# A change to a kernel

A Trainium2 kernel in raw Bass. Each change is traced through the code before it is run; then its result is given, and at the end why.

## The inputs

From the reference program:

~~~python
D_MODEL = 1024
BATCH = 1
SEQ = 2048
DEPTH = 1
DEC_BATCH = 1
DEC_SEQ = 256
PAST_LEN = 128
D_MIX = D_MODEL
D_HYENA = D_MIX // 2
HYENA_GROUPS = 8
HYENA_ORDER = 2
SHORT_CONV = 3
FILTER_BANDS = 16
FILTER_EMB = 1 + 2 * FILTER_BANDS
FILTER_HIDDEN = 64
N_DIR = 2
DECAY_MIN = -math.log(1e-2) / 1.5
DECAY_MAX = -math.log(1e-2) / 0.3
DECAY_SHIFT = 0.05
N_HEADS = 8
QK_NOPE = 64
QK_ROPE = 32
QK_HEAD = QK_NOPE + QK_ROPE
V_HEAD = 64
D_ATTN = N_HEADS * V_HEAD
Q_LORA = 256
KV_LORA = 128
ROPE_THETA = 10000.0
Q_BLOCK = 128
N_EXPERTS = 16
EC_CAPACITY = 2
D_EXPERT = 512
EPS = 1e-6
COL_HYENA = (HYENA_ORDER + 1) * D_HYENA
COL_Q = COL_HYENA + Q_LORA
COL_KV = COL_Q + KV_LORA
D_IN = COL_KV + QK_ROPE
kernel_name = "hymba_hyena_mla_ec_encoder"
~~~

The reference program's inputs, by name, type and shape:

~~~text
x_prompt: float32 [1, 2048, 1024]
x_sample: float32 [1, 256, 1024]
attn_norm: float32 [1, 1024]
w_in: float32 [1, 1024, 1952]
conv_w: float32 [1, 3, 1536]
conv_b: float32 [1, 1536]
filt_w1: float32 [1, 33, 64]
filt_b1: float32 [1, 64]
filt_w2: float32 [1, 64, 64]
filt_b2: float32 [1, 64]
filt_w3: float32 [1, 64, 2048]
filt_freq: float32 [1, 64]
filt_decay: float32 [1, 2, 2, 512]
hyena_bias: float32 [1, 2, 512]
q_a_norm: float32 [1, 256]
w_uq: float32 [1, 256, 768]
kv_a_norm: float32 [1, 128]
w_ukv: float32 [1, 128, 1024]
q_norm: float32 [1, 96]
k_norm: float32 [1, 96]
out_norm: float32 [1, 1024]
w_out: float32 [1, 1024, 1024]
mlp_norm: float32 [1, 1024]
w_router: float32 [1, 1024, 16]
w_gate: float32 [1, 16, 1024, 512]
w_up: float32 [1, 16, 1024, 512]
w_down: float32 [1, 16, 512, 1024]
~~~

## The kernel

This version passes the check below. Parts that the changes do not touch are left out, as marked.

~~~python
import math
from contextlib import ExitStack
# ... lines 3 to 9 stand in the diff
P = 128
D = 1024
KD = D // P
GROUPS = (2048, 256)
T = sum(GROUPS)
NT = T // P
NTP = GROUPS[0] // P
DH = 512
CH = 3 * DH
QL, KVL, RD = 256, 128, 32
CM = QL + KVL + RD
NH, ND, QH, VH = 8, 64, 96, 64
E_N, FE = 16, 512
FEAT, FH = 33, 64
N2 = 64
EPS = 1e-6
U_OFF = (1, GROUPS[0] + 3)
U_ROWS = T + 4
CAPS = tuple(2 * n // E_N for n in GROUPS)
def dft_tables(L):
    N = 2 * L
    N1, T1 = N // N2, L // N2
    J = P // T1
    q = np.arange(N1)
    k1 = np.where(q == 1, N1 // 2, q // 2)
    imag = (q > 1) & (q % 2 == 1)
    t1 = np.arange(T1)
    ang = 2 * np.pi * np.outer(t1, k1) / N1
    fwd = np.where(imag, -np.sin(ang), np.cos(ang))
    inv = fwd.T * np.where(q > 1, 2.0, 1.0)[:, None] / N
    first = np.zeros((2, J, T1, J // 2, N1))
    last = np.zeros((2, J // 2, N1, J, T1))
    for h in range(2):
        for jj in range(J // 2):
            first[h, h * (J // 2) + jj, :, jj, :] = fwd
# ... lines 45 to 71 left out
    return (first.reshape(2, P, P).transpose(1, 0, 2), last.reshape(2, P, P).transpose(1, 0, 2), spec)
def token_order(L):
    T1 = L // N2
    J = P // T1
    i, j, t1 = np.meshgrid(np.arange(N2 // J), np.arange(J), np.arange(T1), indexing="ij")
    return (64 * t1 + i * J + j).reshape(-1)
def feature_tables(L):
    f = np.float32
# ... lines 80 to 86 left out
def tables():
    out = {}
    pos = np.concatenate([np.arange(L, dtype=np.float32) for L in GROUPS])
    inv = np.float32(10000.0) ** (-np.arange(0, RD, 2, dtype=np.float32) / np.float32(RD))
    ang = (pos[:, None] * inv).astype(np.float32)
    out["rope"] = np.concatenate([np.cos(ang), np.cos(ang), -np.sin(ang), np.sin(ang)], 1)
    out["eye"] = np.eye(P)
    for g, L in enumerate(GROUPS):
        out[f"first{g}"], out[f"last{g}"], out[f"spec{g}"] = dft_tables(L)
        out[f"feats{g}"], out[f"negt{g}"], mask = feature_tables(L)
        out[f"mask{g}"] = np.broadcast_to(mask, (FH, L))
    return {"tab_" + k: np.ascontiguousarray(v, dtype=np.float32) for k, v in out.items()}
def in_pairs(eng, n, step):
    step(0, 0)
    step(1, 1)
    if n > 2:
        with eng.Fori(1, n // 2) as i:
# ... lines 104 to 111 left out
    def sem(name):
        TAKEN.append(nc.alloc_semaphore(prefix + name))
        return TAKEN[-1]
# ... lines 115 to 119 left out
def project(nc, io):
    with ExitStack() as ctx:
        def sb(name, shape, dt=F32):
            return ctx.enter_context(nc.sbuf_tensor(name, shape, dt))
        sem = semaphores(nc, ctx, "")
# ... lines 125 to 127 left out
        zero = sb("pj_zero", [4, CH])
# ... lines 129 to 157 left out
        def _(sp):
# ... lines 159 to 162 left out
            def load(t, b, src, again=False):
                if again:
                    sp.wait_ge(normed, t - 1)
                sp.dma_start(x[:, b, :], src).then_inc(x_in[b], 16)
            def store(t, b, row):
                sp.wait_ge(u_moved, 4 * t + 4)
                sp.dma_start(io["U"][bass.ds(row, P), :], u[:, b, 0:CH]).then_inc(u_out[b], 16)
                sp.dma_start(io["C"][rows(t), :], u[:, b, CH:]).then_inc(u_out[b], 16)
# ... lines 171 to 183 left out
        def _(pool):
            pool.memset(zero[:, :], 0.0).then_inc(zeroed, 1)
# ... lines 186 to 189 left out
            for n, r in enumerate(edges):
                pool.dma_start(io["U"][r:r + 1, :], zero[n:n + 1, :]).then_inc(pads, 16)
            def root(t, b):
# ... lines 193 to 195 left out
                pool.tensor_tensor(mse[:, b:b + 1], ms[:, b:b + 1], eps[:, 0:1], ALU.add).then_inc(with_eps, 1)
# ... lines 197 to 253 left out
        def _(dve):
            def norm(t, b):
# ... lines 256 to 258 left out
                dve.tensor_scalar(xn[:, b, :], x[:, b, :], rstd[:, b:b + 1], None, ALU.mult).then_inc(normed, 1)
# ... lines 260 to 267 left out
            for k in range(KD):
                dve.tensor_scalar(w[:, k, :], w[:, k, :], gain[:, k:k + 1], None, ALU.mult).then_inc(scaled, 1)
# ... lines 270 to 279 left out
def latent(nc, io):
    H2 = 2 * NH
    with ExitStack() as ctx:
        def sb(name, shape, dt=F32):
            return ctx.enter_context(nc.sbuf_tensor(name, shape, dt))
        sem = semaphores(nc, ctx, "lt_")
# ... lines 286 to 326 left out
        def _(sp):
# ... lines 328 to 330 left out
            sp.dma_start(gain[:, 0, :], io["q_norm"].to_broadcast([P, QH])).then_inc(wts, 16)
            sp.dma_start(gain[:, 1, :], io["k_norm"].to_broadcast([P, QH])).then_inc(wts, 16)
# ... lines 333 to 353 left out
        def _(pool):
# ... lines 355 to 357 left out
            def front(t, b):
# ... lines 359 to 361 left out
                pool.tensor_tensor(mse[:, b, :], ms[:, b, :], eps[:, 0:2], ALU.add).then_inc(with_eps, 1)
                pool.wait_ge(with_eps, t + 1)
                pool.tensor_tensor(rc[:, b, :], mse[:, b, :], mhalf[:, 0:2], ALU.pow).then_inc(have_rc, 1)
            def back(t, b):
                pool.wait_ge(summed, t + 1)
                pool.tensor_tensor(sse[:, :], ss[:, :], eps[:, :], ALU.add).then_inc(with_eps2, 1)
# ... lines 368 to 373 left out
        def _(act):
            def front(t, b):
# ... lines 376 to 380 left out
                act.activation(junk[:, :], c[:, b, 0:QL], ACT.Square, scale=QL ** -0.5,
                               accum_out=ms[:, b, 0:1]).then_inc(squared, 1)
                act.wait_ge(squared, 2 * t + 1)
                act.activation(junk[:, 0:KVL], c[:, b, QL:QL + KVL], ACT.Square, scale=KVL ** -0.5,
# ... lines 385 to 394 left out
                act.activation(qk[:, b, 0:NH, :], pQ[:, 0:NH * QH].rearrange("p (h d) -> p h d", h=NH),
                               ACT.Copy).then_inc(q_moved, 1)
                act.wait_ge(made, 2 * t + 2)
                act.activation(qk[:, b, NH:, 0:ND], pK[:, :, 0:ND], ACT.Copy).then_inc(k_moved, 1)
# ... lines 399 to 404 left out
                act.activation(sq[:, :, :], qk[:, b, :, :], ACT.Square, scale=QH ** -0.5).then_inc(heads_sq, 1)
            def back(t, b):
# ... lines 407 to 413 left out
                for n in range(4):
                    act.wait_ge(heads_turned, 4 * t + n + 1)
                    act.activation(hT[:, b, 4 * n:4 * n + 4, :], pH[n % 2][0:QH, :, :], ACT.Copy).then_inc(hT_ready, 1)
                act.wait_ge(hT_ready, 4 * t + 4)
                act.dma_start(io["QK"][:, :, rows(t)].rearrange("h d t -> d h t"), hT[:, b, :, :]).then_inc(out_done[b], 16)
                act.dma_start(io["V"][rows(t), :, :], v[:, b, :, :]).then_inc(out_done[b], 16)
# ... lines 420 to 423 left out
        def _(pe):
            pe.wait_ge(wts, WTS)
            pe.wait_ge(scaled, 3)
            def front(t, b):
# ... lines 428 to 436 left out
                for n0, n1 in ((0, 512), (512, NH * QH)):
# ... lines 438 to 446 left out
            def back(t, b):
                pe.wait_ge(roped, t + 1)
                for n in range(4):
                    if not (isinstance(t, int) and t == 0 and n < 2):
                        pe.wait_ge(hT_ready, 4 * t + n - 1)
                    for m in range(4):
                        last = pe.transpose(pH[n % 2][0:QH, m, :], qk[:, b, 4 * n + m, :], eye[:, :])
# ... lines 454 to 456 left out
        def _(dve):
            dve.wait_ge(wts, WTS)
            for k in range(2):
                dve.tensor_scalar(wq[:, k, :], wq[:, k, :], qan[:, k:k + 1], None, ALU.mult).then_inc(scaled, 1)
            dve.tensor_scalar(wkv[:, :], wkv[:, :], kvan[:, 0:1], None, ALU.mult).then_inc(scaled, 1)
            def front(t, b):
                dve.wait_ge(have_rc, t + 1)
                if not early(t):
                    dve.wait_ge(turned, t - 1)
                dve.tensor_scalar(cn[:, b, 0:QL], c[:, b, 0:QL], rc[:, b, 0:1], None, ALU.mult).then_inc(c_normed, 1)
                dve.tensor_scalar(cn[:, b, QL:], c[:, b, QL:QL + KVL], rc[:, b, 1:2], None, ALU.mult).then_inc(c_normed, 1)
                if not early(t):
                    dve.wait_ge(heads_turned, 4 * t - 4)
                dve.tensor_copy(qk[:, b, NH:, ND:], c[:, b, QL + KVL:].unsqueeze(1).to_broadcast([P, NH, RD])
                                ).then_inc(rope_moved, 1)
            def back(t, b):
                x = qk[:, b, :, :]
                turn = x[:, :, ND:]
                half = RD // 2
                dve.wait_ge(heads_sq, t + 1)
                if not (isinstance(t, int) and t == 0):
                    dve.wait_ge(with_eps2, t)
                dve.tensor_reduce(ss[:, :], sq[:, :, :], AX.X, ALU.add).then_inc(summed, 1)
                dve.wait_ge(have_rh, t + 1)
                dve.tensor_tensor(x, x, rh[:, :].unsqueeze(2).to_broadcast([P, H2, QH]), ALU.mult).then_inc(chain, 1)
                dve.wait_ge(chain, 6 * t + 1)
                for g in range(2):
                    dve.tensor_tensor(x[:, NH * g:NH * g + NH, :], x[:, NH * g:NH * g + NH, :],
                                      gain[:, g, :].unsqueeze(1).to_broadcast([P, NH, QH]), ALU.mult).then_inc(chain, 1)
                dve.wait_ge(chain, 6 * t + 3)
                cos, nsin, sin = (rope[:, b, n0:n1].unsqueeze(1).to_broadcast([P, H2, n1 - n0])
                                  for n0, n1 in ((0, RD), (RD, RD + half), (RD + half, 2 * RD)))
                dve.tensor_tensor(ra[:, :, :], turn, cos, ALU.mult).then_inc(chain, 1)
                dve.tensor_tensor(rb[:, :, 0:half], turn[:, :, half:], nsin, ALU.mult).then_inc(chain, 1)
                dve.tensor_tensor(rb[:, :, half:], turn[:, :, 0:half], sin, ALU.mult).then_inc(chain, 1)
# ... lines 492 to 497 stand in the diff
def attend_group(nc, io, g):
    L = GROUPS[g]
    g0 = sum(GROUPS[:g])
# ... lines 501 to 514 stand in the diff
        def ps(name, shape):
# ... lines 516 to 542 stand in the diff
                head(0, 0, True)
                head(1, 1, True)
            with eng.Fori(int(peel), NH // 2 - 1) as i:
                head(2 * i, 0, True)
# ... lines 547 to 615 stand in the diff
            def scores(h, b, n):
# ... lines 617 to 705 stand in the diff
def hyena(nc, io):
    for g in range(2):
        hyena_group(nc, io, g)
        clear_semaphores(nc)
def hyena_group(nc, io, g):
    L = GROUPS[g]
    T1 = L // N2
    J = P // T1
    NI = N2 // J
    N1 = 2 * T1
    with ExitStack() as ctx:
        def sb(name, shape, dt=F32):
            return ctx.enter_context(nc.sbuf_tensor(f"hy{g}_{name}", shape, dt))
        s = {"g": g, "PARTS": J if J < 16 else 1, "L": L, "T1": T1, "J": J, "NI": NI, "N1": N1,
             "h2T": sb("h2T", [FH, L]), "h2M": sb("h2M", [FH, L]),
             "acc": sb("acc", [P, 2, DH]), "rn": sb("rn", [P, DH]),
             "z": sb("z", [P, 3 * NI, DH]),
             "first": sb("first", [P, 2, P]), "last": sb("last", [P, 2, P]), "ones": sb("ones", [P, P])}
        filter_features(nc, io, s)
        short_convolution(nc, io, s)
        for order in range(2):
            filter_first_stage(nc, io, s, order)
            signal_first_stage(nc, io, s, order)
            spectrum_products(nc, io, s, order)
            last_stage(nc, io, s, order)
def stage_rows(x, N1):
    return x[0:N2 * N1, :].rearrange("(t b r) c -> b t r c", b=N1 // 2, r=2)
def token_rows(x, s):
    return x.rearrange("(t i j) c -> i j t c", i=s["NI"], j=s["J"])
def copy_parts(eng, s, tile, dram, sem, store=False):
    a, b = dram.shape[0], dram.shape[1]
    n = 1 if a >= 16 else a
    for m in range(n):
        part, whole = (tile, dram) if n == 1 else (tile[m * b:(m + 1) * b, :], dram[m])
        eng.dma_start(*((whole, part) if store else (part, whole))).then_inc(sem, 16)
def filter_features(nc, io, s):
    g, L = s["g"], s["L"]
    C = min(512, L)
    with ExitStack() as ctx:
        def sb(name, shape):
            return ctx.enter_context(nc.sbuf_tensor(f"ff{g}_{name}", shape, F32))
        sem = semaphores(nc, ctx, f"ff{g}_")
# ... lines 748 to 758 left out
        def _(sp):
            for dst, src in ((feats, io[f"tab_feats{g}"]), (mask, io[f"tab_mask{g}"]), (w1, io["filt_w1"][0]),
                             (w2, io["filt_w2"][0]), (b1, io["filt_b1"]), (b2, io["filt_b2"]), (fr, io["filt_freq"]),
                             (s["first"], io[f"tab_first{g}"]), (s["last"], io[f"tab_last{g}"])):
# ... lines 763 to 774 left out
        def _(dve):
            dve.memset(s["ones"][:, :], 1.0)
            for n, (_, _, b, out) in enumerate(layers):
# ... lines 778 to 780 left out
                dve.tensor_scalar(arg[:, :], pA[:, :], b[:, 0:1], fr[:, 0:1], ALU.add, ALU.mult).then_inc(chain, 1)
                dve.wait_ge(chain, STEPS * n + 1)
                dve.tensor_scalar(turns[:, :], arg[:, :], 1 / (2 * math.pi), ROUND, ALU.mult, ALU.add).then_inc(chain, 1)
                dve.wait_ge(chain, STEPS * n + 2)
                dve.tensor_scalar(turns[:, :], turns[:, :], ROUND, None, ALU.subtract).then_inc(chain, 1)
                for m, part in enumerate(TWO_PI):
                    dve.wait_ge(chain, STEPS * n + 3 + m)
                    dve.scalar_tensor_tensor(arg[:, :], turns[:, :], -part, arg[:, :], ALU.mult, ALU.add).then_inc(chain, 1)
# ... lines 789 to 791 left out
            dve.tensor_tensor(s["h2M"][:, :], s["h2T"][:, :], mask[:, :], ALU.mult).then_inc(masked, 1)
# ... lines 793 to 798 left out
def short_convolution(nc, io, s):
    g, L, NI, J = s["g"], s["L"], s["NI"], s["J"]
    with ExitStack() as ctx:
        def sb(name, shape):
            return ctx.enter_context(nc.sbuf_tensor(f"sc{g}_{name}", shape, F32))
        sem = semaphores(nc, ctx, f"sc{g}_")
# ... lines 805 to 813 left out
        def _(sp):
            for m in range(3):
                sp.dma_start(taps[:, m, :], io["conv_w"][0, m:m + 1, :].to_broadcast([P, CH])).then_inc(wts, 16)
            sp.dma_start(taps[:, 3, :], io["conv_b"].to_broadcast([P, CH])).then_inc(wts, 16)
        def load(eng, i, b):
            for m in range(3):
                copy_parts(eng, s, u[:, b, m, :], shifted[m][i], u_in[b])
        def in_tiles(eng, step):
            if NI > 2:
                with eng.Fori(0, NI // 2 - 1) as i:
# ... lines 824 to 828 left out
        def _(act):
            load(act, 0, 0)
            load(act, 1, 1)
# ... lines 832 to 837 left out
        def _(pool):
            pool.wait_ge(wts, 64)
            def step(i, b, more):
                pool.wait_ge(u_in[b], PARTS * (24 * i - 24 * b + 48))
                pool.tensor_tensor(u[:, b, 0, :], u[:, b, 0, :], taps[:, 0, :], ALU.mult).then_inc(scaled_pool, 1)
            in_tiles(pool, step)
        @block.vector
        def _(dve):
            dve.wait_ge(wts, 64)
            def step(i, b, more):
                dve.wait_ge(u_in[b], PARTS * (24 * i - 24 * b + 48))
                for m in (1, 2):
                    dve.tensor_tensor(u[:, b, m, :], u[:, b, m, :], taps[:, m, :], ALU.mult).then_inc(scaled, 1)
                dve.wait_ge(scaled, 2 * i + 2)
                dve.tensor_tensor(u[:, b, 1, :], u[:, b, 1, :], taps[:, 3, :], ALU.add).then_inc(summed, 1)
                dve.wait_ge(summed, 4 * i + 1)
                dve.tensor_tensor(u[:, b, 1, :], u[:, b, 1, :], u[:, b, 2, :], ALU.add).then_inc(summed, 1)
                dve.wait_ge(summed, 4 * i + 2)
                dve.wait_ge(scaled_pool, i + 1)
                dve.tensor_tensor(u[:, b, 1, :], u[:, b, 1, :], u[:, b, 0, :], ALU.add).then_inc(summed, 1)
# ... lines 858 to 862 left out
def filter_first_stage(nc, io, s, order):
    g, L, NI, N1 = s["g"], s["L"], s["NI"], s["N1"]
    with ExitStack() as ctx:
        def sb(name, shape):
            return ctx.enter_context(nc.sbuf_tensor(f"fs{g}{order}_{name}", shape, F32))
        sem = semaphores(nc, ctx, f"fs{g}{order}_")
# ... lines 869 to 898 left out
        def pairs(eng, step, lag=None):
# ... lines 900 to 914 left out
        def _(sp):
            for d in range(2):
                at = (2 * d + order) * DH
                sp.dma_start(w3[:, d, :], io["filt_w3"][0, :, at:at + DH]).then_inc(wts, 16)
                sp.dma_start(decay[:, d, :], io["filt_decay"][0, d, order:order + 1, :].to_broadcast([P, DH])).then_inc(wts, 16)
            sp.dma_start(negt[:, :], io[f"tab_negt{g}"]).then_inc(wts, 16)
        @block.gpsimd
        def _(pool):
            def step(i, b):
# ... lines 924 to 926 left out
                pool.tensor_tensor(sd[:, b, 0, :], tap[:, b, 0, :], tap[:, b, 1, :], ALU.add).then_inc(mixed, 1)
                pool.tensor_tensor(sd[:, b, 1, :], tap[:, b, 0, :], tap[:, b, 1, :], ALU.subtract).then_inc(mixed, 1)
            pairs(pool, step)
        @block.scalar
        def _(act):
            act.wait_ge(wts, 80)
            def step(i, b):
# ... lines 934 to 938 left out
                for d in range(2):
                    act.activation(win[:, b, d, :], decay[:, d, :], ACT.Exp, scale=negt[:, bass.ds(i, 1)]).then_inc(windows, 1)
# ... lines 941 to 980 left out
        def _(dve):
# ... lines 982 to 992 left out
            def lag(i, b):
                dve.wait_ge(sized, i + 1)
                dve.wait_ge(summed, i)
                dve.tensor_tensor(s["acc"][:, :, :], s["acc"][:, :, :], size[:, b, :, :], ALU.add).then_inc(summed, 1)
            pairs(dve, step, lag)
            dve.wait_ge(total, 1)
            dve.reciprocal(s["rn"][:, :], pA[0][:, :]).then_inc(total, 1)
# ... lines 1000 to 1003 left out
        sem = semaphores(nc, ctx, f"sf{g}{order}_")
# ... lines 1005 to 1032 left out
def spectrum_products(nc, io, s, order):
    g, N1 = s["g"], s["N1"]
    NB = N1 // 2
    with ExitStack() as ctx:
        def sb(name, shape):
            return ctx.enter_context(nc.sbuf_tensor(f"sp{g}{order}_{name}", shape, F32))
        def ps(name):
            return ctx.enter_context(nc.psum_tensor(f"sp{g}{order}_{name}", [P, DH], F32))
        sem = semaphores(nc, ctx, f"sp{g}{order}_")
# ... lines 1042 to 1055 left out
        def load(eng, n, r):
            k1 = {0: NB, 1: 0}.get(n, n - 1) if isinstance(n, int) else n - 1
            pair = 0 if isinstance(n, int) and n < 2 else n - 1
            eng.dma_start(tab[r][:, :, :], io[f"tab_spec{g}"][k1]).then_inc(step_in[r], 16)
            eng.dma_start(rows_in[r][:, :, :], src[pair]).then_inc(step_in[r], 16)
# ... lines 1061 to 1125 left out
        def _(dve):
            def step(n, r, b):
                for m in range(2):
# ... lines 1129 to 1132 left out
                    dve.tensor_tensor(pk[:, b, m, :], kk[:, b, m, :], pX[b][:, :], ALU.mult).then_inc(multiplied, 1)
            over_steps(dve, step, lambda n, r, b: None)
def last_stage(nc, io, s, order):
    g, L, NI, J = s["g"], s["L"], s["NI"], s["J"]
    g0 = sum(GROUPS[:g])
    with ExitStack() as ctx:
        def sb(name, shape):
            return ctx.enter_context(nc.sbuf_tensor(f"ls{g}{order}_{name}", shape, F32))
        sem = semaphores(nc, ctx, f"ls{g}{order}_")
# ... lines 1142 to 1155 left out
        def load(eng, i, b):
            eng.dma_start(gin[:, b, :, :], io["G"][rows(i, 2 * P), :].rearrange("(h p) c -> p h c", h=2)
                          ).then_inc(g_in[b], 16)
# ... lines 1159 to 1166 left out
        def _(sp):
            sp.dma_start(bias[:, :], io["hyena_bias"][0, order:order + 1, :].to_broadcast([P, DH])).then_inc(wts, 16)
# ... lines 1169 to 1194 left out
        def _(pool):
            pool.wait_ge(wts, 16)
            def step(i, b):
                if not early(i):
                    pool.wait_ge(chain, 3 * i - 4)
                pool.tensor_tensor(zb[:, b, :], tile_of(0, i), bias[:, :], ALU.mult).then_inc(biased, 1)
            in_pairs(pool, NI, step)
        @block.vector
        def _(dve):
            def step(i, b):
                dve.wait_ge(y_made, i + 1)
                dve.tensor_tensor(ynorm[:, b, :], s["rn"][:, :], pY[b][:, :], ALU.mult).then_inc(chain, 1)
                dve.wait_ge(chain, 3 * i + 1)
                dve.wait_ge(biased, i + 1)
                dve.tensor_tensor(ynorm[:, b, :], ynorm[:, b, :], zb[:, b, :], ALU.add).then_inc(chain, 1)
# ... lines 1210 to 1212 left out
                dve.tensor_tensor(out[:, b, :] if order == 1 else tile_of(0, i), ynorm[:, b, :], tile_of(1 + order, i),
                                  ALU.mult).then_inc(chain, 1)
            in_pairs(dve, NI, step)
def merge(nc, io):
    with ExitStack() as ctx:
        def sb(name, shape, dt=F32):
            return ctx.enter_context(nc.sbuf_tensor("mg_" + name, shape, dt))
        def ps(name, shape):
            return ctx.enter_context(nc.psum_tensor("mg_" + name, shape, F32))
        sem = semaphores(nc, ctx, "mg_")
# ... lines 1223 to 1235 left out
        x2 = sb("x2", [P, 2, D])
# ... lines 1237 to 1263 left out
        def load(eng, t, b):
            eng.dma_start(y[:, b, 0:DH], io["YH"][rows(t), :]).then_inc(t_in[b], 16)
            eng.dma_start(y[:, b, DH:], io["YA"][rows(t), :]).then_inc(t_in[b], 16)
            eng.dma_start(x[:, b, :], x_rows(t, ("x_prompt", "x_sample"))).then_inc(t_in[b], 16)
        @block.sync
        def _(sp):
            sp.dma_start(eye[:, :], io["tab_eye"]).then_inc(wts, 16)
            sp.dma_start(ogain[:, :], io["out_norm"]).then_inc(wts, 16)
            sp.dma_start(mgain[:, :], io["mlp_norm"].to_broadcast([P, D])).then_inc(wts, 16)
# ... lines 1273 to 1276 left out
        def _(pool):
# ... lines 1278 to 1280 left out
            def of_y(t, b):
# ... lines 1282 to 1284 left out
                pool.tensor_tensor(mye[:, b, :], my[:, b, :], eps[:, :], ALU.add).then_inc(eps_y, 1)
                pool.wait_ge(eps_y, t + 1)
                pool.tensor_tensor(ry[:, b, :], mye[:, b, :], mhalf[:, :], ALU.pow).then_inc(root_y, 1)
            def step(t, b):
# ... lines 1289 to 1293 left out
                pool.tensor_tensor(mxe[:, b:b + 1], mx[:, b:b + 1], eps[:, 0:1], ALU.add).then_inc(eps_x, 1)
# ... lines 1295 to 1299 left out
        def _(act):
            load(act, 0, 0)
            load(act, 1, 1)
            def square_y(t, b):
# ... lines 1304 to 1307 left out
                for h in range(2):
                    act.activation(junk_y[:, h * DH:(h + 1) * DH], y[:, b, h * DH:(h + 1) * DH], ACT.Square,
                                   scale=DH ** -0.5, accum_out=my[:, b, h:h + 1]).then_inc(squared, 1)
# ... lines 1311 to 1329 left out
            def step(t, b):
# ... lines 1331 to 1344 left out
                act.dma_start(x_rows(t, ("y_prompt", "y_sample")), x2[:, b, :]).then_inc(x2_out[b], 16)
# ... lines 1346 to 1400 left out
        def _(dve):
            def norm_y(t, b):
# ... lines 1403 to 1405 left out
                for h in range(2):
                    dve.tensor_scalar(yn[:, b, h * DH:(h + 1) * DH], y[:, b, h * DH:(h + 1) * DH], ry[:, b, h:h + 1],
                                      None, ALU.mult).then_inc(y_normed, 1)
            def step(t, b):
# ... lines 1410 to 1413 left out
                for h in range(2):
                    dve.tensor_tensor(x2[:, b, h * 512:(h + 1) * 512], x[:, b, h * 512:(h + 1) * 512],
                                      pU[:, h * 512:(h + 1) * 512], ALU.add).then_inc(added, 1)
# ... lines 1417 to 1424 left out
            for k in range(KD):
                dve.tensor_scalar(w[:, k, :], w[:, k, :], ogain[:, k:k + 1], None, ALU.mult).then_inc(scaled, 1)
            over_tiles(dve, step)
SLOT_TILES = ((0, 0, P), (0, P, P), (1, 0, CAPS[1]))
# ... lines 1429 to 1431 left out
        def sb(name, dt=F32):
            return ctx.enter_context(nc.sbuf_tensor("mo_" + name, [P, len(SLOT_TILES), E_N], dt))
# ... lines 1434 to 1436 left out
def choose(nc, io, chosen):
    assert CAPS[0] == 2 * P
    with ExitStack() as ctx:
        def sb(name, shape, dt=F32):
            return ctx.enter_context(nc.sbuf_tensor("ch_" + name, shape, dt))
        def ps(name, shape):
            return ctx.enter_context(nc.psum_tensor("ch_" + name, shape, F32))
        sem = semaphores(nc, ctx, "ch_")
# ... lines 1445 to 1457 left out
        inverted, eights = sem("summed"), sem("eights")
# ... lines 1459 to 1481 left out
        def _(act):
            act.wait_ge(chain, 2)
            act.activation(ex[:, :, :], ex[:, :, :], ACT.Exp).then_inc(exps, 1)
# ... lines 1485 to 1488 left out
        def _(dve):
            def step(ins, sem, n):
                ins.then_inc(sem, 1)
# ... lines 1492 to 1497 left out
            dve.tensor_reduce(tot[:, :], ex[:, :, :], AX.X, ALU.add).then_inc(inverted, 1)
            dve.wait_ge(inverted, 1)
# ... lines 1500 to 1505 left out
            for g, order in ((1, 1), (0, 2)):
                dve.wait_ge(aff_ready, order)
                rest = aff[:, sum(GROUPS[:g]):sum(GROUPS[:g + 1])]
# ... lines 1509 to 1525 left out
def experts(nc, io, chosen):
    NC = len(SLOT_TILES)
    FT = FE // P
    starts = [sum(n for _, _, n in SLOT_TILES[:c]) for c in range(NC)]
    with ExitStack() as ctx:
        def sb(name, shape, dt=F32):
            return ctx.enter_context(nc.sbuf_tensor("ex_" + name, shape, dt))
        def ps(name, shape):
            return ctx.enter_context(nc.psum_tensor("ex_" + name, shape, F32))
        sem = semaphores(nc, ctx, "ex_")
# ... lines 1536 to 1575 left out
        def _(sp):
# ... lines 1577 to 1580 left out
            def step(e, b):
                sp.wait_ge(up_made, FT * e + FT)
                load_gu(sp, e + 2, b)
                sp.wait_ge(y_made, NC * e + NC)
# ... lines 1585 to 1589 left out
        def _(pool):
            pool.memset(mark[:, :], 0.0).then_inc(ticks, 1)
            pool.wait_ge(ticks, 1)
            def tick(n):
                pool.wait_ge(ticks, n + 1)
                pool.tensor_tensor(mark[:, 1:2], mark[:, 0:1], mark[:, 0:1], ALU.add).then_inc(ticks, 1)
# ... lines 1596 to 1604 left out
            def step(e, b, more):
                if more:
                    gather(e + 1, 1 - b)
                if not (isinstance(e, int) and e == 0):
                    pool.wait_ge(scattered, 16 * NC * e)
                for c, (g, _, n) in enumerate(SLOT_TILES):
                    pool.wait_ge(y_ready, NC * e + c + 1)
                    tick((NC + 1) * e + 1 + more + c)
                    out = io[("y_prompt", "y_sample")[g]][0]
                    pool.indirect_dma_start(out=out, out_offset=bass.IndirectOffsetOnAxis(ap=now_s[b][0:n, c:c + 1], axis=0),
                                            in_=ys[b][c][0:n, :], in_offset=None, compute_op=ALU.add).then_inc(scattered, 16)
# ... lines 1616 to 1734 left out
def build(nc, io, phases=PHASES):
# ... lines 1736 to 1747 left out
    io = {name: nc.dram_tensor("in_" + name, laid_shape(name), F32, kind="ExternalInput").ap() for name in INPUTS}
    for name, a in tables().items():
        arrays[name] = a
        io[name] = nc.dram_tensor(name, a.shape, F32, kind="ExternalInput").ap()
    for name, shape in SCRATCH.items():
        io[name] = nc.dram_tensor("s_" + name, shape, F32, kind="Internal").ap()
    for name, L in (("y_prompt", GROUPS[0]), ("y_sample", GROUPS[1])):
        io[name] = nc.dram_tensor(name, (1, L, D), F32, kind="ExternalOutput").ap()
# ... lines 1756 to 1758 left out
~~~

## The check

Each version is built for the chip and then run in the instruction-level simulator with its race detector on. The run must end, and the outputs must be finite and agree with the reference within bounds. A version can fail by a data race, a semaphore race, a deadlock, NaN or inf, wrong values, a read of memory that it has not written, or a refusal by the build. The simulator fills memory that was never written with NaN and refuses most reads of bytes that still belong to an earlier tile.

## Change 1, to the kernel above

~~~diff
--- before.py
+++ after.py
@@ -3,7 +3,8 @@
 import numpy as np
 import concourse.bass as bass
 from concourse import mybir
-F32, BF16, I32, U32 = mybir.dt.float32, mybir.dt.bfloat16, mybir.dt.int32, mybir.dt.uint32
+F32, F16, BF16 = mybir.dt.float32, mybir.dt.float16, mybir.dt.bfloat16
+I32, U32 = mybir.dt.int32, mybir.dt.uint32
 ALU = mybir.AluOpType
 ACT = mybir.ActivationFunctionType
 AX = mybir.AxisListType
@@ -492,6 +493,8 @@
                 dve.wait_ge(chain, 6 * t + 6)
                 dve.tensor_tensor(turn, ra[:, :, :], rb[:, :, :], ALU.add).then_inc(roped, 1)
             pipelined(dve, front, back)
+MAX_UNIT = 32.0
+TWO = 2
 def attend(nc, io):
     for g in range(2):
         attend_group(nc, io, g)
@@ -501,14 +504,22 @@
     QB = min(512, L)
     NQ, KT, QT = L // QB, L // P, L // P
     NS = NQ * KT
-    MC = min(1024, L)
-    MS = L // MC
-    SLOTS = QT * MS
+    LONG = NS > 8
+    LAG = 2 if LONG else 1
+    CW = min(512, L)
+    NC = L // CW
+    SLOTS = QT * NC
     TQ = QB // P
-    slot_at = [12 + j * 3 // 2 if NS > SLOTS else 0 for j in range(SLOTS)]
-    turn_at = NS - 3 if NS > SLOTS else 0
+    VC = 1 + 3 * VH
+    VC2 = 1 + 2 * VH
+    split_at = [1 + j // 2 if LONG else 0 for j in range(4 * NC)]
+    slot_at = [10 + j * 47 // SLOTS if LONG else 0 for j in range(SLOTS)]
+    turn_at = 58 if LONG else 0
+    load_at = 14 if LONG else 1
+    norm_at = 3 if LONG else 0
+    store_at = 9 if LONG else 1
+    v_at = [1, 3, 5, 7] if LONG else [1, 1, 1, 1]
     scale = QH ** -0.5
-    VW = P
     with ExitStack() as ctx:
         def sb(name, shape, dt=F32):
             return ctx.enter_context(nc.sbuf_tensor(f"at{g}_{name}", shape, dt))
@@ -516,27 +527,34 @@
             return ctx.enter_context(nc.psum_tensor(f"at{g}_{name}", shape, F32))
         sem = semaphores(nc, ctx, f"at{g}_")
         eye = sb("eye", [P, P])
-        q = [sb(f"q{b}", [QH + 1, L]) for b in range(2)]
-        k = [sb(f"k{b}", [QH + 1, L]) for b in range(2)]
-        v = [sb(f"v{b}", [P, KT, VW]) for b in range(2)]
-        qh = sb("qh", [QH, L], BF16)
-        kh = sb("kh", [QH, L], BF16)
-        mxs = sb("mxs", [P, QT, MS])
+        q, k, v = sb("q", [QH, L]), sb("k", [QH, L]), sb("v", [P, KT, VH])
+        q1 = [sb(f"q1{b}", [QH + 1, L], F16) for b in range(2)]
+        k1 = [sb(f"k1{b}", [QH + 1, L], F16) for b in range(2)]
+        q2 = [sb(f"q2{b}", [QH, L], F16) for b in range(2)]
+        k2 = [sb(f"k2{b}", [QH, L], F16) for b in range(2)]
+        vv = [sb(f"vv{b}", [P, KT, VC], BF16) for b in range(2)]
+        zero = sb("zero", [P, 1])
+        vr = sb("vr", [P, KT, VH])
+        mxs = sb("mxs", [P, QT, NC])
         mx = sb("mx", [P, QT])
-        nmx = sb("nmx", [QT, P])
-        prob = [sb(f"prob{r}", [P, QB]) for r in range(4)]
+        nmx = sb("nmx", [QT, P], F16)
+        pf = sb("pf", [P, 4, QB])
+        p1 = [sb(f"p1{r}", [P, QB], F16) for r in range(4)]
+        p2 = [sb(f"p2{r}", [P, QB], F16) for r in range(4)]
         rec = sb("rec", [P, 2, TQ])
+        osum = sb("osum", [P, 2, TQ, VH])
         o = sb("o", [P, 2, QT, VH])
-        pM = [ps(f"pM{r}", [P, MC]) for r in range(2)]
+        pM = [ps(f"pM{r}", [P, 512]) for r in range(2)]
         pS = [ps(f"pS{r}", [P, 512]) for r in range(2)]
-        pO = [ps(f"pO{r}", [P, 512]) for r in range(2)]
+        pO = [ps(f"pO{r}", [P, 2, 512]) for r in range(2)]
         consts, ready = sem("consts"), sem("ready")
-        head_in = [sem(f"head_in{b}") for b in range(2)]
-        cast, slot_made, slot_max = sem("cast"), sem("slot_made"), sem("slot_max")
-        max_ready, max_turned, max_moved, max_in = sem("max_ready"), sem("max_turned"), sem("max_moved"), sem("max_in")
-        p_free, pS_free, o_free = sem("p_free"), sem("pS_free"), sem("o_free")
-        s_made, inverted = sem("s_made"), sem("inverted")
-        pM_free, o_stored = sem("pM_free"), [sem(f"o_stored{b}") for b in range(2)]
+        qk_in, v_in, split, v_split = sem("qk_in"), sem("v_in"), sem("split"), sem("v_split")
+        slot_made, max_ready, max_turned, max_moved, max_in = (
+            sem("slot_made"), sem("max_ready"), sem("max_turned"), sem("max_moved"), sem("max_in"))
+        p_free, pS_free, o_free, pM_free = sem("p_free"), sem("pS_free"), sem("o_free"), sem("pM_free")
+        s_made, even_done, odd_done = sem("s_made"), sem("even_done"), sem("odd_done")
+        inverted = sem("inverted")
+        o_stored = [sem(f"o_stored{b}") for b in range(2)]
         block = ctx.enter_context(nc.Block())
         def over_heads(eng, head, peel=False):
             if peel:
@@ -547,69 +565,103 @@
                 head(2 * i + 1, 1, True)
             head(NH - 2, 0, True)
             head(NH - 1, 1, False)
-        def load(eng, h, b):
-            eng.dma_start(q[b][0:QH, :], io["QK"][h, :, g0:g0 + L]).then_inc(head_in[b], 16)
-            eng.dma_start(k[b][0:QH, :], io["QK"][h + NH, :, g0:g0 + L]).then_inc(head_in[b], 16)
-            eng.dma_start(v[b][:, :, 0:VH], io["V"][g0:g0 + L, h, :].rearrange("(k p) d -> p k d", p=P)).then_inc(head_in[b], 16)
+        def load(eng, h):
+            eng.dma_start(q[:, :], io["QK"][h, :, g0:g0 + L]).then_inc(qk_in, 16)
+            eng.dma_start(k[:, :], io["QK"][h + NH, :, g0:g0 + L]).then_inc(qk_in, 16)
+            eng.dma_start(v[:, :, :], io["V"][g0:g0 + L, h, :].rearrange("(k p) d -> p k d", p=P)).then_inc(v_in, 16)
+        def rest(eng, h, b, n):
+            r = (b * NS + n) % 4
+            eng.wait_ge(p_free, NS * h + n + 1)
+            eng.wait_ge(pS_free, NS * h + n + 3)
+            eng.tensor_tensor(p2[r][:, :], pf[:, r, :], p1[r][:, :], ALU.subtract).then_inc(
+                odd_done if n % 2 else even_done, 1)
         @block.sync
         def _(sp):
             sp.dma_start(eye[:, :], io["tab_eye"]).then_inc(consts, 16)
-            load(sp, 0, 0)
+            load(sp, 0)
             def put_max(h, b):
                 sp.wait_ge(max_moved, h + 1)
-                sp.dma_start(q[b][QH:QH + 1, :], nmx[:, :]).then_inc(max_in, 16)
+                sp.dma_start(q1[b][QH:QH + 1, :], nmx[:, :]).then_inc(max_in, 16)
             with sp.Fori(0, NH // 2) as i:
                 put_max(2 * i, 0)
                 put_max(2 * i + 1, 1)
             sp.wait_ge(max_in, 16 * NH)
         @block.gpsimd
         def _(pool):
+            pool.memset(zero[:, :], 0.0).then_inc(ready, 1)
+            pool.wait_ge(ready, 1)
             for b in range(2):
-                pool.memset(k[b][QH:QH + 1, :], 1.0).then_inc(ready, 1)
-                pool.wait_ge(ready, 3 * b + 1)
-                pool.memset(v[b][:, :, VH:VH + 1], 1.0).then_inc(ready, 1)
-                pool.wait_ge(ready, 3 * b + 2)
-                pool.memset(v[b][:, :, VH + 1:], 0.0).then_inc(ready, 1)
-                pool.wait_ge(ready, 3 * b + 3)
+                pool.memset(k1[b][QH:QH + 1, :], MAX_UNIT).then_inc(ready, 1)
+                pool.wait_ge(ready, 2 * b + 2)
+                pool.memset(vv[b][:, :, 0:1], 1.0).then_inc(ready, 1)
+                pool.wait_ge(ready, 2 * b + 3)
+            def split_v(h, b, m):
+                parts = vv[b][:, :, 1:].rearrange("p k (s d) -> p s k d", s=3)
+                pool.wait_ge(v_split, 4 * h + m) if m else pool.wait_ge(v_in, 16 * h + 16)
+                nil = zero[:, :].unsqueeze(2).to_broadcast([P, KT, VH])
+                if m == 0:
+                    ins = pool.tensor_tensor(parts[:, 0, :, :], v[:, :, :], nil, ALU.add)
+                elif m == 1:
+                    ins = pool.tensor_tensor(vr[:, :, :], v[:, :, :], parts[:, 0, :, :], ALU.subtract)
+                elif m == 2:
+                    ins = pool.tensor_tensor(parts[:, 1, :, :], vr[:, :, :], nil, ALU.add)
+                else:
+                    ins = pool.tensor_tensor(parts[:, 2, :, :], vr[:, :, :], parts[:, 1, :, :], ALU.subtract)
+                ins.then_inc(v_split, 1)
             def store(h, b):
                 pool.wait_ge(o_free, NQ * h + NQ + 2)
                 pool.dma_start(io["YA"][g0:g0 + L, bass.ds(h * VH, VH)].rearrange("(k p) d -> p k d", p=P),
                                o[:, b, :, :]).then_inc(o_stored[b], 16)
-            with pool.Fori(0, NH // 2) as i:
-                store(2 * i, 0)
-                store(2 * i + 1, 1)
+            def head(h, b, more):
+                for n in range(NS):
+                    if n % 2:
+                        rest(pool, h, b, n)
+                    if more:
+                        for m in range(4):
+                            if v_at[m] == n:
+                                if m == 0:
+                                    pool.wait_ge(p_free, NS * h + 4)
+                                split_v(h + 1, 1 - b, m)
+                    if n == store_at and not (isinstance(h, int) and h == 0):
+                        store(h - 1, 1 - b)
+            for m in range(4):
+                split_v(0, 0, m)
+            over_heads(pool, head, peel=True)
+            store(NH - 1, 1)
             for b in range(2):
                 pool.wait_ge(o_stored[b], 16 * NH // 2)
         @block.scalar
         def _(act):
             act.sem_inc(pS_free, 2)
+            act.wait_ge(split, 4 * NC)
+            act.wait_ge(v_split, 4)
+            load(act, 1)
             def head(h, b, more):
                 for n in range(NS):
                     r = b * NS + n
                     act.wait_ge(s_made, NS * h + n + 1)
                     act.wait_ge(p_free, NS * h + n + 1)
-                    act.activation(prob[r % 4][:, :], pS[r % 2][:, 0:QB], ACT.Exp, scale=scale).then_inc(pS_free, 1)
-                    if n == min(3, NS - 1) and more:
-                        act.wait_ge(p_free, NS * h + 4)
-                        load(act, h + 1, 1 - b)
+                    act.activation(pf[:, r % 4, :], pS[r % 2][:, 0:QB], ACT.Exp, scale=scale)
+                    act.activation(p1[r % 4][:, :], pS[r % 2][:, 0:QB], ACT.Exp, scale=scale).then_inc(pS_free, 1)
+                    if n == load_at and more and not (isinstance(h, int) and h == NH - 2):
+                        act.wait_ge(split, 4 * NC * h + 8 * NC)
+                        act.wait_ge(v_split, 4 * h + 8)
+                        load(act, h + 2)
             over_heads(act, head)
         @block.tensor
         def _(pe):
             pe.sem_inc(p_free, 4)
             pe.wait_ge(consts, 16)
-            pe.wait_ge(ready, 6)
-            def slot(h, j):
+            pe.wait_ge(ready, 5)
+            def slot(h, b, j):
                 if j == 0:
-                    pe.wait_ge(cast, 2 * h + 2)
+                    pe.wait_ge(split, 4 * NC * h + 2 * NC)
                     if not (isinstance(h, int) and h == 0):
                         pe.wait_ge(max_moved, h)
-                pe.wait_ge(pM_free, SLOTS * h + j + 1)
-                for c in range(0, MC, 512):
-                    n = min(512, MC)
-                    at = (j % MS) * MC + c
-                    last = pe.matmul(pM[j % 2][:, c:c + n], qh[:, (j // MS) * P:(j // MS + 1) * P], kh[:, at:at + n],
-                                     start=True, stop=True)
-                last.then_inc(slot_made, 1)
+                pe.wait_ge(pM_free, TWO * SLOTS * h + TWO * (j + 1))
+                at = (j % NC) * CW
+                pe.matmul(pM[j % 2][:, 0:CW], q1[b][0:QH, (j // NC) * P:(j // NC + 1) * P], k1[b][0:QH, at:at + CW],
+                          start=True, stop=True).then_inc(slot_made, TWO)
             def turn_max(h):
                 pe.wait_ge(max_ready, h + 1)
                 pe.transpose(pM[0][0:QT, 0:P], mx[:, :], eye[:, :]).then_inc(max_turned, 1)
@@ -617,89 +669,117 @@
                 r = b * NS + n
                 qb, kt = n // KT, n % KT
                 if n == 0:
-                    pe.wait_ge(head_in[b], 24 * h - 24 * b + 48)
+                    pe.wait_ge(split, 4 * NC * h + 4 * NC)
                     pe.wait_ge(max_in, 16 * h + 16)
                 pe.wait_ge(pS_free, NS * h + n + 1)
-                pe.matmul(pS[r % 2][:, 0:QB], k[b][:, kt * P:(kt + 1) * P], q[b][:, qb * QB:(qb + 1) * QB],
-                          start=True, stop=True).then_inc(s_made, 1)
+                keys, queries = slice(kt * P, (kt + 1) * P), slice(qb * QB, (qb + 1) * QB)
+                pe.matmul(pS[r % 2][:, 0:QB], k1[b][:, keys], q1[b][:, queries], start=True, stop=False)
+                pe.matmul(pS[r % 2][:, 0:QB], k1[b][0:QH, keys], q2[b][:, queries], start=False, stop=False)
+                pe.matmul(pS[r % 2][:, 0:QB], k2[b][:, keys], q1[b][0:QH, queries], start=False, stop=True
+                          ).then_inc(s_made, 1)
             def values(h, b, n):
-                r = b * NS + n
+                r = (b * NS + n) % 4
                 qb, kt = n // KT, n % KT
                 o_at = (b * NQ + qb) % 2
-                pe.wait_ge(pS_free, NS * h + n + 3)
+                pe.wait_ge(odd_done if n % 2 else even_done, NS // 2 * h + n // 2 + 1)
+                if n == 0:
+                    pe.wait_ge(v_split, 4 * h + 4)
                 if kt == 0:
                     pe.wait_ge(o_free, NQ * h + qb + 1)
                 for t in range(TQ):
-                    last = pe.matmul(pO[o_at][:, t * VW:(t + 1) * VW], prob[r % 4][:, t * P:(t + 1) * P],
-                                     v[b][:, kt, :], start=(kt == 0 and t == 0), stop=(kt == KT - 1),
-                                     skip_group_check=True)
+                    for part, cols in ((p1, VC), (p2, VC2)):
+                        last = pe.matmul(pO[o_at][:, t // 2, (t % 2) * VC:(t % 2) * VC + cols],
+                                         part[r][:, t * P:(t + 1) * P], vv[b][:, kt, 0:cols],
+                                         start=(kt == 0 and t % 2 == 0 and part is p1), stop=(kt == KT - 1),
+                                         skip_group_check=True)
                 last.then_inc(p_free, 1)
             def head(h, b, more):
                 for n in range(NS):
-                    if n + 1 < NS:
-                        scores(h, b, n + 1)
+                    if n + LAG < NS:
+                        scores(h, b, n + LAG)
                     elif more:
-                        scores(h + 1, 1 - b, 0)
+                        scores(h + 1, 1 - b, n + LAG - NS)
                     values(h, b, n)
                     if more:
                         for j in range(SLOTS):
                             if slot_at[j] == n:
-                                slot(h + 1, j)
+                                slot(h + 1, 1 - b, j)
                         if n == turn_at:
                             turn_max(h + 1)
             for j in range(SLOTS):
-                slot(0, j)
+                slot(0, 0, j)
             turn_max(0)
-            scores(0, 0, 0)
+            for n in range(LAG):
+                scores(0, 0, n)
             over_heads(pe, head)
         @block.vector
         def _(dve):
-            dve.sem_inc(pM_free, 2)
+            dve.sem_inc(pM_free, 2 * TWO)
             dve.sem_inc(o_free, 2)
-            def casts(h, b):
-                dve.wait_ge(head_in[b], 24 * h - 24 * b + 48)
-                dve.tensor_copy(qh[:, :], q[b][0:QH, :]).then_inc(cast, 1)
-                dve.tensor_copy(kh[:, :], k[b][0:QH, :]).then_inc(cast, 1)
+            def split_qk(h, b, j):
+                first, (x, x1, x2) = j < 2 * NC, ((q, q1[b], q2[b]), (k, k1[b], k2[b]))[j % 2]
+                c = slice((j // 2 % NC) * CW, (j // 2 % NC + 1) * CW)
+                if j == 0:
+                    dve.wait_ge(qk_in, 32 * h + 32)
+                if first:
+                    dve.tensor_copy(x1[0:QH, c], x[:, c]).then_inc(split, 1)
+                else:
+                    dve.wait_ge(split, 4 * NC * h + j - 2 * NC + 1)
+                    dve.tensor_tensor(x2[:, c], x[:, c], x1[0:QH, c], ALU.subtract).then_inc(split, 1)
             def slot(h, j):
-                dve.wait_ge(slot_made, SLOTS * h + j + 1)
-                ins = dve.tensor_reduce(mxs[:, j // MS, j % MS:j % MS + 1], pM[j % 2][:, :], AX.X, ALU.max)
-                ins.then_inc(pM_free, 1)
+                dve.wait_ge(slot_made, TWO * SLOTS * h + TWO * (j + 1))
+                dve.tensor_reduce(mxs[:, j // NC, j % NC:j % NC + 1], pM[j % 2][:, 0:CW], AX.X, ALU.max
+                                  ).then_inc(pM_free, TWO)
             def join(h):
-                dve.wait_ge(pM_free, SLOTS * h + SLOTS + 2)
+                dve.wait_ge(pM_free, TWO * SLOTS * h + TWO * (SLOTS + 2))
                 if not (isinstance(h, int) and h == 0):
                     dve.wait_ge(max_turned, h)
                 dve.tensor_reduce(mx[:, :], mxs[:, :, :], AX.X, ALU.max).then_inc(max_ready, 1)
                 dve.wait_ge(max_turned, h + 1)
                 if not (isinstance(h, int) and h == 0):
                     dve.wait_ge(max_in, 16 * h)
-                dve.tensor_scalar(nmx[:, :], pM[0][0:QT, 0:P], -1.0, None, ALU.mult).then_inc(max_moved, 1)
+                dve.tensor_scalar(nmx[:, :], pM[0][0:QT, 0:P], -1.0 / MAX_UNIT, None, ALU.mult).then_inc(max_moved, 1)
             def normalise(h, b, qb):
                 o_at = (b * NQ + qb) % 2
                 dve.wait_ge(p_free, NS * h + KT * (qb + 1) + 4)
                 if qb == 0 and not early(h):
                     dve.wait_ge(o_stored[b], 8 * h - 8 * b)
-                both = pO[o_at][:, 0:TQ * VW].rearrange("p (t d) -> p t d", t=TQ)
-                dve.reciprocal(rec[:, o_at, :], both[:, :, VH]).then_inc(inverted, 1)
-                dve.wait_ge(inverted, NQ * h + qb + 1)
-                dve.tensor_tensor(o[:, b, qb * TQ:(qb + 1) * TQ, :], both[:, :, 0:VH],
+                tiles = max(1, TQ // 2)
+                sums = pO[o_at][:, 0:tiles, 0:(TQ // tiles) * VC].rearrange("p a (t d) -> p a t d", d=VC)
+                shape = lambda x: x.rearrange("p (a t) d -> p a t d", a=tiles)
+                dve.reciprocal(rec[:, o_at, :].rearrange("p (a t) -> p a t", a=tiles), sums[:, :, :, 0]).then_inc(inverted, 1)
+                for a in range(tiles):
+                    dve.tensor_reduce(osum[:, o_at, a * (TQ // tiles):(a + 1) * (TQ // tiles), :],
+                                      sums[:, a, :, 1:].rearrange("p t (s d) -> p t d s", s=3), AX.X, ALU.add
+                                      ).then_inc(inverted, 1)
+                dve.wait_ge(inverted, (tiles + 1) * (NQ * h + qb + 1))
+                dve.tensor_tensor(o[:, b, qb * TQ:(qb + 1) * TQ, :], osum[:, o_at, :, :],
                                   rec[:, o_at, :].unsqueeze(2).to_broadcast([P, TQ, VH]), ALU.mult).then_inc(o_free, 1)
             def head(h, b, more):
-                if more:
-                    casts(h + 1, 1 - b)
                 for n in range(NS):
+                    if n % 2 == 0:
+                        rest(dve, h, b, n)
+                    if n % KT == norm_at:
+                        if n >= KT:
+                            normalise(h, b, n // KT - 1)
+                        elif not (isinstance(h, int) and h == 0):
+                            normalise(h - 1, 1 - b, NQ - 1)
                     if more:
+                        for j in range(4 * NC):
+                            if split_at[j] == n:
+                                split_qk(h + 1, 1 - b, j)
                         for j in range(SLOTS):
                             if slot_at[j] == n:
                                 slot(h + 1, j)
                         if n == turn_at:
                             join(h + 1)
-                    if n % KT == KT - 1:
-                        normalise(h, b, n // KT)
-            casts(0, 0)
+            for j in range(4 * NC):
+                split_qk(0, 0, j)
             for j in range(SLOTS):
                 slot(0, j)
             join(0)
             over_heads(dve, head, peel=True)
+            normalise(NH - 1, 1, NQ - 1)
 TWO_PI = (6.28125, 0.0019340515136718750, 2 * math.pi - 6.28125 - 0.0019340515136718750)
 ROUND = 1.5 * 2.0 ** 23
 PI_BELOW = 3.1415925
~~~

### Trace

1. Hunks in order.
 - Imports add `F16`.
 - New constants are `MAX_UNIT` and `TWO`.
 - Geometry changes: `LAG`, `CW`, `NC`, `SLOTS`, `VC`=193, `VC2`=129, and the `*_at` schedule lists.
 - Tiles: single fp32 `q`,`k`,`v`; fp16 `q1,k1,q2,k2`; bf16 `vv`; `pf,p1,p2`; `osum`; `vr`. PSUM `pM` and `pO` are resized.
 - Semaphores `qk_in, v_in, split, v_split, even_done, odd_done` replace `head_in, cast, slot_max`.
 - Loads move to one buffer. `rest` runs on pool (odd n) and vector (even n). Pool gains `split_v`.
 - Scalar writes `pf` then `p1`. PE has three score matmuls and eight value matmuls per step for group 0.
 - Vector gains `split_qk`, scaled `nmx` and a delayed `normalise`.

2. Numbers. Group 0: NQ=4, KT=16, NS=64, LAG=2, NC=4, SLOTS=64, TQ=4. Group 1: QB=256, NQ=1, KT=2, NS=2, LAG=1, NC=1, SLOTS=2, TQ=2.

3. PSUM: `pM` 2 banks, `pS` 2, `pO` 2×2=4, total 8 of 8. SBUF per partition for group 0: q,k 16K; v,vr 8K; q1,k1,q2,k2 32K; vv about 12K; pf 8K; p1,p2 8K; osum 2K; o 8K; the rest is under 2K. That is far below 208K.

4. Does each value output fit, and do its written bits hold? In one bank t=0 takes columns 0..192 and t=1 takes 193..385, under 512. `start=(kt == 0 and t % 2 == 0 and part is p1)` clears the bank once; t=1's p1 then overwrites cleared columns and p2 adds to 129 of them. The Trainium skill's PSUM page allows this: first_mm once, groups on disjoint columns. It closes.

5. Ready count: zero makes 1, b=0 makes 2 and 3, b=1 makes 4 and 5. The waits `2*b+2`, `2*b+3` and PE's 5 agree. Row 96 of k1 is memset to 32, and row 96 of q1 comes from the DMA of `nmx` (fp16 to fp16, so no cast). 32·(−max/32) gives −max. `vv` column 0 is 1; columns 1..192 come from `split_v`. All bytes have writers.

6. `load` into single buffers. Scalar at head h waits `4*NC*h + 8*NC` on split and `4*h+8` on v_split, meaning head h+1 is fully split, then loads h+2. Heads 0..5 load 2..7; head 6 is skipped by `h == NH - 2`, and head 7 has more False. Both qk_in DMAs are awaited together by `32*h + 32`, and the next pair starts only after the splits. No partial count is usable.

7. `split_qk`, group 0: `split_at` runs 1..8. j=8 waits 16h+1, the matching j=0 copy; j=15 waits 16h+8. PE `slot` j=0 waits 16h+8, all first halves. Old readers of `q1[1-b]` on PE are scores and slots of head h−1. Vector has passed `rest(h,0)`, which needs exp(h,0), hence s_made(h,0), issued after every score of h−1. In group 1 the splits at n=0 also follow `rest`. It closes.

8. `split_v`: m=0 in head h waits `p_free` NS·h+4, all values through h−1, and v_in 16(h+1)+16. m=1..3 wait v_split 4(h+1)+m. `vr`'s former reader finished before the load that v_in reports. `values` n=0 waits 4h+4.

9. Probability ring: r=(b·NS+n)%4. Scalar waits p_free NS·h+n+1, so values(n−4) is done, and values followed that slot's `rest`; so pf, p1 and p2 are free. Is `pf` visible when only `p1` increments? The skill's PSUM page calls the ScalarE queue strict FIFO and says updates attached to an engine instruction fire on its completion. FIFO alone speaks of issue and not plainly of completion. The kernel's `dve.memset(s["ones"][:, :], 1.0)` also carries no increment, but the lines ordering its reader are left out. This rests on in-order completion and is a small residual risk.

10. `even_done` has vector alone and `odd_done` pool alone. values(n) waits 32h+n//2+1 in group 0: n=0 gives 1, n=63 gives 32. Right for both owners.

11. Slots: TWO per step. Initial pM_free is 4; slot j needs 2(j+1), so j=2 needs 6, one reduction done. `join` needs 128h+132 = 4 + 128(h+1), all reduced. `turn_max` then reuses pM[0], and the next j=0 waits max_moved. The overview states "compute semaphores by 1", while these instructions carry 2. Whether the builder enforces it is not shown. Arithmetic is consistent and no two increment patterns satisfy one wait. This remains a possible refusal.

12. Deadlock, group 0: last slot j=63 sits at n=56, turn at 58, scores(h+1,0) at n=62. Vector reaches `join` after rest(58), whose score PE issued at n=56. PE's slot at n needs rest≤n, which vector (even n) and pool (odd n) do; vector does its own before its own slot wait. Fine.

13. Deadlock, group 1: PE at n=0 issues scores(h,1), values(h,0), two slots and the turn; at n=1 scores(h+1,0) waits max_in, supplied by vector's n=0 work, then values(h,1) waits pool's rest(1), which needs exp(h,1), already scored. Scalar's load wait needs pool's splits of h+1, whose v was loaded a head earlier. No cycle.

14. `normalise`: PE needs o_free G+1, so index G−2 is done; vector does G−1 at offset 3 (group 0). `inverted` adds tiles+1: 3 or 2, and the wait matches. The rewrite of `osum` is ordered through PE's o_free wait and then p_free. Store(h−1) waits NQ·h+2, met by the normalise at n=3 or n=0. With h=2, group 1, the o_stored wait is 8−8=0. Final stores make 64 per b, as awaited. The reduce input is [P,2,64,3] from PSUM, one PSUM operand, fp32 output, so no low-precision accumulation.

15. Operands: pool reads and writes only SBUF. bf16 at `vv` element 1 is 2-byte aligned, legal by the SBUF page. Values mix fp16 stationary with bf16 moving operands; the Trainium skill does not say this is barred.

16. Numerics: scores drop q2·k2, near 2^-22; v has three bf16 parts; numerator and denominator share p1+p2. The rounded max, with normalised heads, moves the exponent slightly and cancels. The exp stays near 1 at most, inside fp16. Within plausible bounds.

17. Weighing: waits, counts, banks and values all close. The riskiest new access is `pf` read by `rest`, closed by `eng.wait_ge(pS_free, NS * h + n + 3)` given in-order completion on the scalar engine. Next come refusals over the increment of 2 or the mixed dtypes, neither shown. The forecast is a pass.

Verdict before the run: it passes the check (chance of passing: 73 in 100).

### Result

The version passed the check.

## Why change 1 passed

A near version deadlocked:

~~~text
DeadlockException: Deadlock detected!
simulate(): machine quiescent with 22 timeline(s) still parked — deadlock:
  core 0 I-10614: parked on SemWait { wait: SyncWait { sync_type: semaphore, id: 171, ant_name: Some("at1_max_moved"), wait_mode: sem_ge_reg, wait_value: None, wait_reg: Some("SP_tmp_10611") }, receive_overhead_ns: 0 }
  core 0 I-10644: parked on SemWait { wait: SyncWait { sync_type: semaphore, id: 174, ant_name: Some("at1_pS_free"), wait_mode: sem_ge_imm, wait_value: Some(4), wait_reg: None }, receive_overhead_ns: 35 }
[cut]
~~~

From that version to this one:

~~~diff
--- before.py
+++ after.py
@@ -516,5 +516,5 @@
     slot_at = [10 + j * 47 // SLOTS if LONG else 0 for j in range(SLOTS)]
     turn_at = 58 if LONG else 0
-    load_at = 14 if LONG else 0
+    load_at = 14 if LONG else 1
     norm_at = 3 if LONG else 0
     store_at = 9 if LONG else 1
~~~

The fragile place is group 1, where NS is 2 and the scalar queue must keep feeding the engines that its load waits for. After the exps of step `load_at`, scalar waits `act.wait_ge(v_split, 4 * h + 8)`, all four V splits of head h+1. Pool issues those at n = 1 (`v_at` is `[1, 1, 1, 1]`), behind `rest(pool, h, b, n)`, which waits `pS_free` at `NS * h + n + 3`, or 2h+4.

That value needs both exps of head h. With `load_at = 14 if LONG else 1`, scalar has issued both before it blocks, so pool can pass.

The near version used 0. Scalar then blocks after exp(0,0) with `pS_free` at 3, waiting for `v_split` 8, while pool waits for 4 before its first split: a cycle. The message shows a park on `at1_pS_free` with `wait_value: Some(4)`, which is pool's `rest` at h = 0, n = 1. The park on `at1_max_moved` is likely the sync engine's `put_max`, a downstream wait.

Group 0 has room: the splits end at n = 7 on pool and n = 8 on vector, and scalar blocks only after step 14. The deciding rule, that a queue cannot pass its own blocked wait, comes from the code's waits and the message.

The trace in hindsight. The forecast was right. Step 13 decided the deadlock question, but "No cycle" rests on "whose v was loaded a head earlier". It omits that pool's splits stand behind `rest` at n = 1 and that `load_at` 1 puts exp(h,1) ahead of scalar's wait. Step 12 omits scalar's load wait for group 0.

Step 14 is right at "With h=2, group 1, the o_stored wait is 8−8=0", though terse: in head 2 vector calls `normalise(h - 1, 1 - b, NQ - 1)`, so the call has h = 1 and b = 1, and the wait is 8·1 − 8·1 = 0. The call for head 2 itself comes in head 3 and waits 16, met by store(0) in head 1.

Step 17 named `pf`, not this cycle, as the riskiest place. The pass settles for the checker the doubts over increments of 2, fp16 with bf16 operands, and `pf` under one later increment; it settles none of them for a chip.

To carry over. When a change makes an engine wait mid-loop for work that another engine does behind a wait on the first engine's output, write out both queues for the shortest loop (here NS = 2) and check that the output is issued before the wait.
